# A change to a kernel

A Trainium2 kernel in Tile for eight cores. Each change is traced through the code before it is run; then its result is given, and at the end why.

## The inputs

From the reference program:

~~~python
D_MODEL = 1024
BATCH = 1
SEQ = 1024
DEPTH = 1
SSD_EXPAND = 2
SSD_D_INNER = SSD_EXPAND * D_MODEL
SSD_HEAD_DIM = 64
SSD_N_HEADS = SSD_D_INNER // SSD_HEAD_DIM
SSD_N_GROUPS = 4
SSD_HEADS_PER_GROUP = SSD_N_HEADS // SSD_N_GROUPS
SSD_D_STATE = 128
SSD_CONV_WIDTH = 4
SSD_CHUNK = 128
SSD_CONV_DIM = SSD_D_INNER + 2 * SSD_N_GROUPS * SSD_D_STATE
DT_MIN = 1e-3
DT_MAX = 1e-1
SC_WIDTH = D_MODEL
SC_CONV_WIDTH = 3
N_BRANCHES = 2
D_FF = 2816
FFN_CONV_WIDTH = 3
EPS = 1e-6
IN_SPLIT_SIZES = (SSD_D_INNER, SSD_CONV_DIM, SSD_N_HEADS,
                  SC_WIDTH, SC_WIDTH, SC_WIDTH, N_BRANCHES * D_MODEL)
D_IN_PROJ = sum(IN_SPLIT_SIZES)
kernel_name = "hybrid_ssd_shortconv_adaln_block"
~~~

The reference program's inputs, by name, type and shape, before any split over the cores:

~~~text
x: bfloat16 [1, 1024, 1024]
c: bfloat16 [1, 1024]
ada_w: bfloat16 [1, 1024, 6144]
ada_b: bfloat16 [1, 6144]
mix_pre_g: bfloat16 [1, 1024]
mix_post_g: bfloat16 [1, 1024]
w_in: bfloat16 [1, 1024, 10272]
ssd_conv_w: bfloat16 [1, 4, 3072]
ssd_conv_b: bfloat16 [1, 3072]
ssd_dt_bias: bfloat16 [1, 32]
ssd_a_log: bfloat16 [1, 32]
ssd_d: bfloat16 [1, 32]
ssd_norm_g: bfloat16 [1, 2048]
w_ssd_out: bfloat16 [1, 2048, 1024]
sc_conv_w: bfloat16 [1, 3, 1024]
w_sc_out: bfloat16 [1, 1024, 1024]
w_o: bfloat16 [1, 1024, 1024]
ffn_pre_g: bfloat16 [1, 1024]
ffn_post_g: bfloat16 [1, 1024]
w_up: bfloat16 [1, 1024, 5632]
ffn_conv_w: bfloat16 [1, 3, 5632]
ffn_conv_b: bfloat16 [1, 5632]
w_down: bfloat16 [1, 2816, 1024]
~~~

## The kernel

This version passes the check below.

~~~python
import concourse.bass as bass
import concourse.tile as tile
from concourse import mybir
from contextlib import ExitStack
G = [list(range(8))]
BF = mybir.dt.bfloat16
F32 = mybir.dt.float32
AL = mybir.AluOpType
AF = mybir.ActivationFunctionType
MESH = ("core_a", "core_b", "hbm")
EPS = 1e-6
SYNC = mybir.DependencyInfo(mybir.DependencyClass.Sync, mybir.DependencyReason.DATA)
def input_shard_spec():
    return {"ada_w": (None, MESH, None), "c": (None, MESH)}
def kernel(tc, ins, outs):
    with ExitStack() as st:
        _body(tc, ins, outs, st)
def _body(tc, ins, outs, st):
    nc = tc.nc
    pid = nc.partition_id()
    ds = bass.ds
    nstream = [0]
    def run(g):
        for _ in g:
            pass
    open_ = st.enter_context
    ET = mybir.EngineType
    reg = ExitStack()
    reg.enter_context(tc.manual_schedule(engines={ET.PE, ET.Activation, ET.DVE, ET.Pool}))
    def exchange(dst, src, kind, pat):
        nstream[0] += 1
        with tc.collective(replica_groups=G, shared_outs=[dst], sems=1, stream="x%d" % nstream[0]) as cc:
            inc = cc.remote_dma_broadcast_einops(dst, src, remote_sem=cc.sems[0], **{kind: pat})
            cc.wait_inc(cc.sems[0], inc, acquire=[dst])
    x_in, w_in = ins["x"][0], ins["w_in"][0]
    loads = []
    def load(out, in_, depth=4):
        d = nc.sync.dma_start(out=out, in_=in_)
        if len(loads) >= depth:
            tc.add_manual_dep(d.ins, loads[-depth].ins.name, SYNC, reason="bounded load queue")
        loads.append(d)
        return d
    kp = lambda ap: ap.rearrange("(k p) n -> p k n", p=128)
    sb = lambda name, bufs=1, side=None, **kw: tc.sbuf_pool(name=name, bufs=bufs, side=side, **kw)
    pers = open_(sb("pers"))
    psm = open_(tc.psum_pool(name="psm", bufs=3))
    psf = open_(tc.psum_pool(name="psf", bufs=1))
    def mm():
        return psm.tile([128, 512], F32, name="mm")
    OB, OC, OX, OZ, OSB, OSC, OSH, OG, OD = 0, 128, 256, 512, 768, 896, 1024, 1152, 1408
    s1s = ExitStack()
    s1 = s1s.enter_context(sb("s1", side="right"))
    tmp = s1s.enter_context(sb("tmp", bufs=2, side="right"))
    mvp = s1s.enter_context(sb("mvp", bufs=4, side="right"))
    es = ExitStack()
    ea = es.enter_context(sb("early"))
    cc_ = ea.tile([128, 1], BF, name="cc_")
    nc.scalar.dma_start(out=cc_[:], in_=ins["c"].rearrange("o p -> p o"))
    adaw = ea.tile([128, 6144], BF, name="adaw")
    load(adaw[:, 0:1024], ins["ada_w"][0, :, 0:1024])
    load(adaw[:, 1024:2048], ins["ada_w"][0, :, 1024:2048])
    rows = ea.tile([96, 128], BF, name="rows")
    rowS = ea.tile([5, 512], BF, name="rowS")
    rowC = ea.tile([3, 128], BF, name="rowC")
    rowF = ea.tile([4, 704], BF, name="rowF")
    r8 = lambda ap: ap.rearrange("(a p) -> a p", p=128)
    nc.scalar.dma_start(out=rows[0:48, :], in_=r8(ins["ada_b"][0]))
    nc.scalar.dma_start(out=rows[48:56, :], in_=r8(ins["mix_pre_g"][0]))
    ident = pers.tile([128, 128], BF, name="ident")
    ones = pers.tile([128, 128], BF, name="ones")
    tri = pers.tile([128, 128], BF, name="tri")
    slow = pers.tile([128, 128], BF, name="slow")
    pair = pers.tile([128, 128], F32, name="pair")
    mh = pers.tile([128, 4], F32, name="mh")
    nc.vector.memset(ones[:], 1.0)
    nc.vector.memset(mh[:], -0.5)
    nc.gpsimd.affine_select(out=ident[:], in_=ones[:], compare_op=AL.is_equal, fill=0.0, base=0,
                            pattern=[[-1, 128]], channel_multiplier=1)
    xts = []
    for t in range(8):
        xt = ea.tile([128, 1024], BF, name="xt%d" % t)
        load(xt[:], x_in[t * 128:(t + 1) * 128, :])
        xts.append(xt)
    wso = pers.tile([128, 16, 1024], BF, name="wso")
    wup = pers.tile([128, 8, 704], BF, name="wup")
    prmG = pers.tile([128, 96], F32, name="prmG")
    prmS = pers.tile([128, 4, 5], F32, name="prmS")
    prmC = pers.tile([128, 3], F32, name="prmC")
    prmF = pers.tile([128, 6, 4], F32, name="prmF")
    mod = pers.tile([128, 48], F32, name="mod")
    a1 = pers.tile([128, 8], F32, name="a1")
    a2 = pers.tile([128, 8], F32, name="a2")
    xres = pers.tile([128, 2, 512], BF, name="xres")
    gb1 = pers.tile([128, 512], BF, name="gb1")
    gb2 = pers.tile([128, 512], BF, name="gb2")
    grecv = pers.tile([128, 8, 2, 256], BF, name="grecv")
    screcv = [pers.tile([128, 8, 64], BF, name="screcv%d" % h) for h in range(2)]
    yrecv = [pers.tile([128, 8, 2, 64], BF, name="yrecv%d" % h) for h in range(2)]
    x1 = [pers.tile([128, 512], F32, name="x1_%d" % h) for h in range(2)]
    win = s1.tile([128, 8, 1412], BF, name="win")
    hT = s1.tile([128, 8, 1024], BF, name="hT")
    dtb = s1.tile([128, 4], BF, name="dtb")
    alog = s1.tile([128, 4], BF, name="alog")
    dcol0 = s1.tile([128, 2], BF, name="dcol0")
    grp = (pid // 2) * 128
    g0 = 8224
    sd = lambda out, in_: nc.sync.dma_start(out=out, in_=in_)
    keep = tc.keep_in_program_order
    pd_ = lambda out, in_: keep(nc.gpsimd.dma_start(out=out, in_=in_))
    def wload(dst, off, n):
        for hk in range(2):
            load(win[:, hk * 4:hk * 4 + 4, dst:dst + n], kp(w_in[hk * 512:hk * 512 + 512, ds(off, n)]))
    scw, scb = ins["ssd_conv_w"][0], ins["ssd_conv_b"]
    wload(OC, grp + 4608, 128)
    for dst, off, n in ((256, grp + 2048, 128), (384, grp + 2560, 128), (0, pid * 256, 256)):
        sd(rowS[0:4, dst:dst + n], scw[:, ds(off, n)])
        sd(rowS[4:5, dst:dst + n], scb[:, ds(off, n)])
    wload(OB, grp + 4096, 128)
    load(win[:, :, OD:OD + 4], kp(w_in[:, ds(pid * 4 + 5120, 4)]))
    wload(OG, pid * 128 + g0, 128)
    wload(OG + 128, pid * 128 + g0 + 1024, 128)
    sd(dtb[:], ins["ssd_dt_bias"][:, ds(pid * 4, 4)].to_broadcast([128, 4]))
    sd(alog[:], ins["ssd_a_log"][:, ds(pid * 4, 4)].to_broadcast([128, 4]))
    wload(OX, pid * 256 + 2048, 256)
    wload(OZ, pid * 256, 256)
    wload(OSC, pid * 128 + 6176, 128)
    wload(OSH, pid * 128 + 7200, 128)
    wload(OSB, pid * 128 + 5152, 128)
    for i in range(4):
        load(adaw[:, 2048 + i * 1024:3072 + i * 1024], ins["ada_w"][0, :, 2048 + i * 1024:3072 + i * 1024])
    for k in range(16):
        load(wso[:, k], ins["w_ssd_out"][0][k * 128:(k + 1) * 128, :])
    def pool_loads():
        for i in range(2):
            for j in range(2):
                pd_(dcol0[i * 64:(i + 1) * 64, j:j + 1], ins["ssd_d"][:, ds(pid * 4 + 2 * j + i, 1)].to_broadcast([64, 1]))
        pd_(rows[56:64, :], r8(ins["ffn_pre_g"][0]))
        pd_(rows[64:72, :], r8(ins["mix_post_g"][0]))
        pd_(rows[72:80, :], r8(ins["ffn_post_g"][0]))
        pd_(rows[80:96, :], r8(ins["ssd_norm_g"][0]))
        pd_(rowC[:], ins["sc_conv_w"][0][:, ds(pid * 128, 128)])
        for dst, off in ((0, pid * 352), (352, pid * 352 + 2816)):
            pd_(rowF[0:3, dst:dst + 352], ins["ffn_conv_w"][0][:, ds(off, 352)])
            pd_(rowF[3:4, dst:dst + 352], ins["ffn_conv_b"][:, ds(off, 352)])
        for h in range(2):
            for d in range(2):
                pd_(xres[d * 64:(d + 1) * 64, h, :], x_in[ds(pid * 64 + h * 512, 64), d * 512:(d + 1) * 512])
    cf = ea.tile([128, 1], F32, name="cf")
    cs = ea.tile([128, 1], BF, name="cs")
    nc.scalar.activation(cf[:], cc_[:], AF.Tanh, scale=0.5)
    nc.vector.tensor_scalar(cf[:], cf[:], 0.5, 0.5, op0=AL.mult, op1=AL.add)
    nc.vector.tensor_tensor(cs[:], cf[:], cc_[:], op=AL.mult)
    def modpart(lo, hi):
        n = hi - lo
        mp = psf.tile([128, 32], F32, name="psc")
        for j in range(n):
            nc.tensor.matmul(mp[:, j:j + 1], adaw[:, (lo + j) * 128:(lo + j + 1) * 128], cs[:], start=True, stop=True)
        src = pers.tile([128, n], F32, name="msrc%d" % lo)
        dst = pers.tile([128, 8, n], F32, name="mdst%d" % lo)
        nc.vector.tensor_copy(src[:], mp[:, 0:n])
        exchange(dst[:], src[:], "repeat", "R p f -> S p R f")
        return dst
    def modsum(dst, lo, hi):
        nc.vector.tensor_reduce(mod[:, lo:hi], dst[:].rearrange("p r n -> p n r"), axis=mybir.AxisListType.X, op=AL.add)
        nc.vector.tensor_tensor(mod[:, lo:hi], mod[:, lo:hi], prmG[:, lo:hi], op=AL.add)
    m0 = modpart(0, 16)
    prt = psf.tile([128, 96], BF, name="tr")
    nc.tensor.transpose(prt[:, 0:56], rows[0:56, :], ident[0:56, 0:56])
    nc.vector.tensor_copy(prmG[:, 0:56], prt[:, 0:56])
    dgs = [ea.tile([128, 128], BF, name="dgt%d" % t) for t in range(8)]
    sss = [ea.tile([128, 1], F32, name="ss%d" % t) for t in range(8)]
    sqs = {e: ea.tile([128, 1024], BF, name="sq" + e) for e in "ad"}
    def sq(t, on_act):
        if on_act:
            nc.scalar.activation(sqs["a"][:], xts[t][:], AF.Square, scale=1.0 / 32, accum_out=sss[t][:])
        else:
            nc.vector.scalar_tensor_tensor(sqs["d"][:], xts[t][:], 1.0 / 1024, xts[t][:], op0=AL.mult, op1=AL.mult, accum_out=sss[t][:])
    def rstd(t):
        nc.vector.tensor_scalar(sss[t][:], sss[t][:], EPS, None, op0=AL.add)
        nc.gpsimd.tensor_tensor(sss[t][:], sss[t][:], mh[:, 0:1], op=AL.pow)
    def dg_(t):
        nc.vector.tensor_scalar(dgs[t][:], ident[:], sss[t][:], None, op0=AL.mult)
    def hpart(hf, kk):
        i = (hf * 8 + kk) % 6
        pt = mm() if i % 2 == 0 else psf.tile([128, 512], F32, name=("pdf", "pea", "pyst")[i // 2])
        for t in range(4):
            nc.tensor.matmul(pt[:, t * 128:(t + 1) * 128], xts[hf * 4 + t][:, kk * 128:(kk + 1) * 128], dgs[hf * 4 + t][:],
                             start=True, stop=True)
        dsth = hT[:, kk, hf * 512:(hf + 1) * 512]
        if kk % 2 == 0:
            nc.scalar.activation(dsth, pt[:], AF.Identity, scale=a1[:, kk:kk + 1], bias=mod[:, kk:kk + 1])
        else:
            nc.vector.tensor_scalar(dsth, pt[:], a1[:, kk:kk + 1], mod[:, kk:kk + 1], op0=AL.mult, op1=AL.add)
    sq(0, True)
    sq(1, False)
    rstd(0)
    sq(2, True)
    rstd(1)
    dg_(0)
    sq(3, True)
    rstd(2)
    dg_(1)
    sq(4, False)
    rstd(3)
    dg_(2)
    sq(5, True)
    dg_(3)
    modsum(m0, 0, 16)
    nc.vector.scalar_tensor_tensor(a1[:], mod[:, 8:16], 1.0, prmG[:, 48:56], op0=AL.add, op1=AL.mult)
    rstd(4)
    for kk in range(8):
        hpart(0, kk)
        if kk == 3:
            rstd(5)
        if kk == 5:
            dg_(4)
            dg_(5)
    sq(6, False)
    sq(7, True)
    rstd(6)
    rstd(7)
    dg_(6)
    dg_(7)
    nc.gpsimd.affine_select(out=tri[:], in_=ones[:], compare_op=AL.is_ge, fill=0.0, base=0,
                            pattern=[[1, 128]], channel_multiplier=-1)
    nc.gpsimd.affine_select(out=slow[:], in_=ones[:], compare_op=AL.is_ge, fill=0.0, base=-1,
                            pattern=[[-1, 128]], channel_multiplier=1)
    nc.gpsimd.memset(pair[:], 0.0)
    for b in (0, 64, -64):
        nc.gpsimd.affine_select(out=pair[:], in_=pair[:], compare_op=AL.not_equal, fill=1.0, base=b,
                                pattern=[[-1, 128]], channel_multiplier=1)
    pool_loads()
    upre = s1.tile([128, 4, 4 + 1024], BF, name="upre")
    nc.gpsimd.memset(upre[:, :, 0:4], 0.0)
    chp = s1.tile([128, 2 + 1024], BF, name="chp")
    nc.gpsimd.memset(chp[:, 0:2], 0.0)
    reg.close()
    reg.enter_context(tc.manual_schedule(engines={ET.PE, ET.Pool}))
    def params_s():
        p = psf.tile([128, 4, 8], BF, name="tr")
        for i in range(4):
            nc.tensor.transpose(p[:, i, 0:5], rowS[:, i * 128:(i + 1) * 128], ident[0:5, 0:5])
        keep(nc.vector.tensor_scalar(prmS[:], p[:, :, 0:5], 0.5, None, op0=AL.mult))
    def params_rest():
        p = psf.tile([128, 96], BF, name="tr")
        nc.tensor.transpose(p[:], rows[:], ident[0:96, 0:96])
        keep(nc.vector.tensor_copy(prmG[:, 56:96], p[:, 56:96]))
        p = psf.tile([128, 7, 4], BF, name="tr")
        for i, (o, n) in enumerate(((0, 128), (128, 128), (256, 96), (352, 128), (480, 128), (608, 96))):
            nc.tensor.transpose(p[0:n, i], rowF[:, o:o + n], ident[0:4, 0:4])
        nc.tensor.transpose(p[:, 6, 0:3], rowC[:], ident[0:3, 0:3])
        pv, fv = (x_[:, 0:6].rearrange("p (v j) c -> p v j c", v=2) for x_ in (p, prmF))
        keep(nc.vector.tensor_copy(fv[:, :, 0:2], pv[:, :, 0:2]))
        nc.vector.tensor_copy(fv[0:96, :, 2], pv[0:96, :, 2])
        nc.vector.tensor_copy(prmC[:], p[:, 6, 0:3])
    xbc = s1.tile([128, 4, 1024], BF, name="xbc")
    state = s1.tile([128, 256], F32, name="state")
    sdec = s1.tile([128, 256], F32, name="sdec")
    ct0 = s1.tile([128, 512], BF, name="ct0")
    cols = (OX, OX + 128, OB, OC)
    yT = [s1.tile([128, 2, 512], BF, name="yT%d" % h) for h in range(2)]
    scs = [s1.tile([128, 512], BF, name="scs%d" % h) for h in range(2)]
    def proj(col, n):
        p = mm()
        for k in range(8):
            (keep if k == 0 else id)(nc.tensor.matmul(p[:], win[:, k, col:col + 128], hT[:, k, n * 512:(n + 1) * 512], start=(k == 0), stop=(k == 7)))
        return p
    accs = {}
    def xhead(i, n, between=None):
        p = proj(cols[i], n)
        if between:
            between()
        o = 4 + n * 512
        nc.scalar.copy(upre[:, i, o:o + 512], p[:])
        accs[i] = tmp.tile([128, 512], BF, name="cacc")
        nc.scalar.activation(accs[i][:], p[:], AF.Identity, scale=prmS[:, i, 3:4], bias=prmS[:, i, 4:5])
        if n:
            nc.gpsimd.tensor_scalar(ct0[:], upre[:, i, o - 3:o + 509], prmS[:, i, 0:1], 1.0, op0=AL.mult, op1=AL.mult)
    def xtail(i, n):
        acc = accs.pop(i)
        o = 4 + n * 512
        def tap(k):
            if n and k == 0:
                return ct0
            t2 = tmp.tile([128, 512], BF, name="ct")
            nc.vector.tensor_scalar(t2[:], upre[:, i, o - 3 + k:o + 509 + k], prmS[:, i, k:k + 1], None, op0=AL.mult)
            return t2
        def add(t2):
            nc.vector.tensor_tensor(acc[:], acc[:], t2[:], op=AL.add)
        ta = tap(2)
        tb = tap(1)
        add(ta)
        ta = tap(0)
        add(tb)
        add(ta)
        th = tmp.tile([128, 512], BF, name="th")
        nc.scalar.activation(th[:], acc[:], AF.Tanh)
        nc.vector.scalar_tensor_tensor(xbc[:, i, n * 512:(n + 1) * 512], th[:], 1.0, acc[:], op0=AL.add, op1=AL.mult)
    def xbc_part(i, n, between=None):
        xhead(i, n, between)
        xtail(i, n)
    zs = {}
    def z_part(j, n):
        p = proj(OZ + j * 128, n)
        th = tmp.tile([128, 512], BF, name="th")
        nc.scalar.activation(th[:], p[:], AF.Tanh, scale=0.5)
        if j == 0:
            zs[n] = s1.tile([128, 2, 512], BF, name="zs")
        nc.vector.scalar_tensor_tensor(zs[n][:, j], th[:], 1.0, p[:], op0=AL.add, op1=AL.mult)
    def sc_part(n):
        p = proj(OSC, n)
        cb = tmp.tile([128, 512], BF, name="th")
        nc.scalar.copy(cb[:], p[:])
        yield
        p = proj(OSH, n)
        o = 2 + n * 512
        nc.vector.tensor_tensor(chp[:, o:o + 512], cb[:], p[:], op=AL.mult)
        yield
        acc = tmp.tile([128, 512], BF, name="cacc")
        nc.vector.tensor_scalar(acc[:], chp[:, o:o + 512], prmC[:, 2:3], None, op0=AL.mult)
        for k in range(2):
            t2 = tmp.tile([128, 512], BF, name="ct")
            s = 2 - k
            nc.vector.tensor_scalar(t2[:], chp[:, o - s:o - s + 512], prmC[:, k:k + 1], None, op0=AL.mult)
            nc.vector.tensor_tensor(acc[:], acc[:], t2[:], op=AL.add)
        p = proj(OSB, n)
        nc.vector.tensor_tensor(scs[n][:], acc[:], p[:], op=AL.mult)
        yield
        exchange(screcv[n][:], scs[n][:].rearrange("p (s t) -> p s t", s=8), "rearrange", "R p S t -> S p R t")
    gts = ea.tile([64, 2, 8, 256], BF, name="gts")
    dtx = s1.tile([128, 8, 4], F32, name="dtx")
    def gates(c):
        pg = mm()
        for k in range(8):
            nc.tensor.matmul(pg[:, 0:260], hT[:, k, c * 128:(c + 1) * 128], win[:, k, OG:OG + 260], start=(k == 0), stop=(k == 7))
        for b in range(2):
            nc.scalar.activation(gts[:, c // 4, 2 * (c % 4) + b], pg[b * 64:(b + 1) * 64, 0:256], AF.Tanh, scale=0.5)
        nc.scalar.copy(dtx[:, c], pg[:, 256:260])
    w32 = lambda n: s1.tile([128, 32], F32, name=n)
    ab, e1, dt, adt, hdt, hdw = (w32(n) for n in ("ab", "e1", "dt", "adt", "hdt", "hdw"))
    dec = s1.tile([128, 64], F32, name="dec")
    adtb = s1.tile([128, 32], BF, name="adtb")
    aex = s1.tile([128, 4], F32, name="aex")
    dcol = s1.tile([128, 2], F32, name="dcol")
    dgD = s1.tile([128, 2, 128], BF, name="dgD")
    def dt_chain_a():
        dtxf = dtx[:].rearrange("p c h -> p (c h)")
        (nc.vector.tensor_tensor(dtx[:], dtx[:], dtb[:].unsqueeze(1).to_broadcast([128, 8, 4]), op=AL.add))
        nc.vector.tensor_scalar(ab[:], dtxf, -1.0, None, op0=AL.mult)
        nc.vector.tensor_tensor(ab[:], ab[:], dtxf, op=AL.max)
        nc.scalar.activation(e1[:], ab[:], AF.Exp, scale=-1.0)
        nc.scalar.activation(e1[:], e1[:], AF.Ln, bias=1.0)
        nc.vector.scalar_tensor_tensor(dt[:], dtxf, 0.0, e1[:], op0=AL.max, op1=AL.add)
        dt3 = dt[:].rearrange("p (c h) -> p c h", h=4)
        nc.vector.tensor_tensor(adt[:].rearrange("p (c h) -> p c h", h=4), dt3,
                                aex[:].unsqueeze(1).to_broadcast([128, 8, 4]), op=AL.mult)
        nc.vector.tensor_copy(adtb[:], adt[:])
    def dt_chain_b():
        pd = psf.tile([128, 64], F32, name="psc")
        nc.tensor.matmul(pd[:, 0:32], slow[:], adtb[:], start=True, stop=True)
        nc.tensor.matmul(pd[:, 32:64], ones[:], adtb[:], start=True, stop=True)
        nc.scalar.activation(dec[:], pd[:], AF.Exp)
        nc.vector.tensor_scalar(hdt[:], dt[:], 0.5, None, op0=AL.mult)
        nc.vector.tensor_tensor(hdw[:], hdt[:], dec[:, 0:32], op=AL.mult)
        keep(nc.vector.tensor_scalar(dcol[:], dcol0[:], 0.5, None, op0=AL.mult))
        for j in range(2):
            nc.vector.tensor_scalar(dgD[:, j], ident[:], dcol[:, j:j + 1], None, op0=AL.mult)
    stbs, pre = {}, {}
    mvt = {}
    def cpre(c):
        cs_ = slice(c * 128, (c + 1) * 128)
        h4 = slice(c * 4, c * 4 + 4)
        mv = mvt[c][:].rearrange("p h l -> p (h l)")
        mT = tmp.tile([128, 4, 128], BF, name="mT")
        pdf = psf.tile([128, 512], F32, name="pdf")
        nc.tensor.matmul(pdf[:], slow[:], mv, start=True, stop=True)
        nc.scalar.activation(mT[:].rearrange("p h l -> p (h l)"), pdf[:], AF.Exp)
        psc = psf.tile([128, 128], F32, name="psc")
        nc.tensor.matmul(psc[:], xbc[:, 2, cs_], xbc[:, 3, cs_], start=True, stop=True)
        cea = None
        if c > 0:
            cea = tmp.tile([128, 4, 128], BF, name="cea")
            pea = psf.tile([128, 512], F32, name="pea")
            nc.tensor.matmul(pea[:], ones[:], mv, start=True, stop=True)
            nc.scalar.activation(cea[:].rearrange("p h l -> p (h l)"), pea[:], AF.Exp)
        sm = tmp.tile([128, 128], BF, name="sm")
        nc.vector.tensor_tensor(sm[:], psc[:], tri[:], op=AL.mult)
        nc.vector.tensor_tensor(mT[:], mT[:], sm[:].unsqueeze(1).to_broadcast([128, 4, 128]), op=AL.mult)
        pt = psf.tile([128, 3, 128], BF, name="tr")
        for i in (2, 0, 1):
            nc.tensor.transpose(pt[:, i], xbc[:, i, cs_], ident[:])
        xb = tmp.tile([128, 3, 128], BF, name="xb")
        nc.scalar.copy(xb[:], pt[:])
        xdt = tmp.tile([128, 4, 64], BF, name="xdt")
        xdw = tmp.tile([128, 4, 64], BF, name="xdw")
        xh = xb[:, 0:2].rearrange("p a (b c) -> p (a b) c", c=64)
        if c < 7:
            nc.gpsimd.tensor_tensor(xdw[:], xh, hdw[:, h4].unsqueeze(2).to_broadcast([128, 4, 64]), op=AL.mult)
        nc.gpsimd.tensor_tensor(xdt[:], xh, hdt[:, h4].unsqueeze(2).to_broadcast([128, 4, 64]), op=AL.mult)
        if c > 0:
            nc.vector.tensor_tensor(cea[:], cea[:], xbc[:, 3, cs_].unsqueeze(1).to_broadcast([128, 4, 128]), op=AL.mult)
        pre[c] = (mT, cea, xb, xdt, xdw)
    def cpost(c):
        n, i4 = c // 4, c % 4
        cs_ = slice(c * 128, (c + 1) * 128)
        ls = slice(i4 * 128, (i4 + 1) * 128)
        mT, cea, xb, xdt, xdw = pre.pop(c)
        pyst = psf.tile([128, 512], F32, name="pyst")
        py = pyst[:, 0:256].rearrange("p (a b) -> p a b", a=2)
        pst = pyst[:, 256:512]
        if c < 7:
            nc.tensor.matmul(pst, xb[:, 2], xdw[:].rearrange("p h c -> p (h c)"), start=True, stop=True)
        for h in range(4):
            if h % 2 == 0:
                nc.tensor.matmul(py[:, h // 2], dgD[:, h // 2], xbc[:, h // 2, cs_], start=True, stop=False)
            o = py[(h % 2) * 64:(h % 2) * 64 + 64, h // 2]
            nc.tensor.matmul(o, xdt[:, h], mT[:, h], start=False, stop=(c == 0))
            if c > 0:
                nc.tensor.matmul(o, stbs[c][:, h * 64:(h + 1) * 64], cea[:, h], start=False, stop=True)
        if c < 7:
            if c == 0:
                nc.vector.tensor_copy(state[:], pst)
            else:
                nc.vector.tensor_tensor(state[:], sdec[:], pst, op=AL.add)
            stbs[c + 1] = tmp.tile([128, 256], BF, name="stb")
            nc.gpsimd.tensor_copy(stbs[c + 1][:], state[:])
            if c < 6:
                nc.gpsimd.tensor_tensor(sdec[:].rearrange("p (h c) -> p h c", c=64), state[:].rearrange("p (h c) -> p h c", c=64),
                                        dec[:, 36 + c * 4:40 + c * 4].unsqueeze(2).to_broadcast([128, 4, 64]), op=AL.mult)
        nc.vector.tensor_tensor(yT[n][:, :, ls], py, zs[n][:, :, ls], op=AL.mult)
        if i4 == 3:
            exchange(yrecv[n][:], yT[n][:].rearrange("p c (s t) -> p c s t", s=8), "rearrange", "R p c S t -> S p R c t")
    def pairsum(s, name):
        p = psf.tile([128, 1], F32, name="psc")
        nc.tensor.matmul(p[:], pair[:], s[:], start=True, stop=True)
        r = L.tile([128, 1], F32, name=name)
        nc.vector.tensor_scalar(r[:], p[:], EPS, None, op0=AL.add)
        nc.gpsimd.tensor_tensor(r[:], r[:], mh[:, 0:1], op=AL.pow)
        return r
    r4 = lambda ap: ap.rearrange("p (r f) -> p r f", f=128)
    def s4_sc(th):
        p = mm()
        for r in range(8):
            for d in range(2):
                nc.tensor.matmul(p[d * 64:(d + 1) * 64, :], screcv[th][:, r], wsc[:, r, d * 512:(d + 1) * 512], start=(r == 0), stop=(r == 7))
        ysc = L.tile([128, 512], BF, name="ysc")
        nc.vector.scalar_tensor_tensor(r4(ysc[:]), grecv[:, 0:4, th, 128:256], 1.0, r4(p[:]), op0=AL.add, op1=AL.mult)
        return ysc
    def s4(th, ysc):
        yf = yrecv[th][:].rearrange("p r c t -> p (r c) t")
        sq = L.tile([128, 16, 64], BF, name="sq4")
        yg = L.tile([128, 16, 64], BF, name="yg")
        nc.scalar.activation(sq[:], yf, AF.Square)
        def gain(g):
            nc.gpsimd.tensor_tensor(yg[:, g * 4:g * 4 + 4], yf[:, g * 4:g * 4 + 4],
                                    prmG[:, 80 + g * 4:84 + g * 4].unsqueeze(2).to_broadcast([128, 4, 64]), op=AL.mult)
        gain(0)
        gain(1)
        yield
        pq = psf.tile([128, 4], F32, name="psc")
        for g in range(4):
            for k in range(4):
                for d in range(2):
                    nc.tensor.matmul(pq[d * 64:(d + 1) * 64, g:g + 1], sq[:, g * 4 + k], ones[:, 0:1], start=(k == 0), stop=(k == 3))
        rg = L.tile([128, 4], F32, name="rg")
        nc.vector.tensor_scalar(rg[:], pq[:], 1.0 / 512, EPS, op0=AL.mult, op1=AL.add)
        nc.gpsimd.tensor_tensor(rg[:], rg[:], mh[:, 0:4], op=AL.pow)
        gain(2)
        gain(3)
        acc = L.tile([128, 512], F32, name="acc")
        for g in range(4):
            yield
            p = mm()
            for k in range(4):
                for d in range(2):
                    nc.tensor.matmul(p[d * 64:(d + 1) * 64, :], yg[:, g * 4 + k], wso[:, g * 4 + k, d * 512:(d + 1) * 512],
                                     start=(k == 0), stop=(k == 3))
            if g == 0:
                nc.scalar.activation(acc[:], p[:], AF.Copy, scale=rg[:, 0:1])
            else:
                nc.vector.scalar_tensor_tensor(acc[:], p[:], rg[:, g:g + 1], acc[:], op0=AL.mult, op1=AL.add)
        mix = L.tile([128, 512], BF, name="mix")
        nc.vector.scalar_tensor_tensor(r4(mix[:]), grecv[:, 0:4, th, 0:128], 1.0, r4(acc[:]), op0=AL.add, op1=AL.mult)
        nc.vector.tensor_tensor(mix[:], mix[:], ysc[th][:], op=AL.add)
        yield
        pt = psm.tile([128, 4, 128], BF, name="mm")
        for j in range(4):
            nc.tensor.transpose(pt[:, j], mix[:, j * 128:(j + 1) * 128], ident[:])
        mixT = L.tile([128, 4, 128], BF, name="mixT")
        nc.scalar.copy(mixT[:], pt[:])
        yield
        pm = mm()
        for k in range(8):
            for d in range(2):
                nc.tensor.matmul(pm[d * 64:(d + 1) * 64, :], mixT[:, k % 4, (k // 4) * 64:(k // 4) * 64 + 64],
                                 wo[:, k, d * 512:(d + 1) * 512], start=(k == 0), stop=(k == 7))
        s2 = L.tile([128, 1], F32, name="s2")
        junk = L.tile([128, 512], F32, name="acc")
        nc.scalar.activation(junk[:], pm[:], AF.Square, scale=0.5 / 32, accum_out=s2[:])
        yield
        r2 = pairsum(s2, "r2")
        s3 = L.tile([128, 1], F32, name="s3")
        nc.vector.scalar_tensor_tensor(x1[th][:], pm[:], r2[:], gb1[:], op0=AL.mult, op1=AL.mult)
        nc.vector.tensor_tensor(x1[th][:], x1[th][:], xres[:, th], op=AL.add)
        junk = L.tile([128, 512], F32, name="acc")
        nc.scalar.activation(junk[:], x1[th][:], AF.Square, scale=1.0 / 32, accum_out=s3[:])
        yield
        r3 = pairsum(s3, "r3")
        xn = L.tile([128, 512], BF, name="mix")
        nc.vector.tensor_scalar(xn[:], x1[th][:], r3[:], None, op0=AL.mult)
        yield
        h2s = L.tile([128, 8, 64], BF, name="h2s")
        pts = [psm.tile([128, 2, 128], BF, name="mm") for _ in range(2)]
        for j in range(4):
            nc.tensor.transpose(pts[j // 2][:, j % 2], xn[:, j * 128:(j + 1) * 128], ident[:])
        for j in range(4):
            for d in range(2):
                kk = d * 4 + j
                o, i_ = h2s[:, kk], pts[j // 2][:, j % 2, d * 64:(d + 1) * 64]
                if j < 2:
                    nc.scalar.activation(o, i_, AF.Identity, scale=a2[:, kk:kk + 1], bias=mod[:, 24 + kk:25 + kk])
                else:
                    nc.vector.tensor_scalar(o, i_, a2[:, kk:kk + 1], mod[:, 24 + kk:25 + kk], op0=AL.mult, op1=AL.add)
        exchange(h2[th][:], h2s[:], "repeat", "R p a b -> S p a R b")
    def mvs(c):
        mvt[c] = mvp.tile([128, 4, 128], BF, name="mv")
        nc.gpsimd.tensor_tensor(mvt[c][:], tri[:].unsqueeze(1).to_broadcast([128, 4, 128]),
                                adt[:, c * 4:c * 4 + 4].unsqueeze(2).to_broadcast([128, 4, 128]), op=AL.mult)
    xbc_part(3, 0, params_s)
    for kk in range(8):
        hpart(1, kk)
    for c in range(8):
        gates(c)
        if c == 1:
            keep(nc.scalar.activation(aex[:], alog[:], AF.Exp))
            keep(nc.vector.tensor_scalar(aex[:], aex[:], -1.0, None, op0=AL.mult))
    dt_chain_a()
    xbc_part(2, 0)
    m1 = modpart(16, 48)
    for c in range(2):
        mvs(c)
    exchange(grecv[0:64], gts[:], "rearrange", "R p h S f -> S p R h f")
    for c in range(2, 4):
        mvs(c)
    xbc_part(0, 0)
    dt_chain_b()
    xbc_part(1, 0)
    z_part(0, 0)
    z_part(1, 0)
    sc = sc_part(0)
    next(sc)
    cpre(0)
    xhead(3, 1)
    params_rest()
    cpre(1)
    xtail(3, 1)
    cpost(0)
    next(sc)
    xhead(2, 1)
    cpre(2)
    xtail(2, 1)
    cpost(1)
    run(sc)
    xhead(0, 1)
    cpre(3)
    xtail(0, 1)
    cpost(2)
    xhead(1, 1)
    cpost(3)
    xtail(1, 1)
    modsum(m1, 16, 48)
    nc.vector.scalar_tensor_tensor(a2[:], mod[:, 32:40], 1.0, prmG[:, 56:64], op0=AL.add, op1=AL.mult)
    gv = pers.tile([128, 16], F32, name="gv")
    nc.vector.scalar_tensor_tensor(gv[:, 0:8], mod[:, 16:24], 0.5, prmG[:, 64:72], op0=AL.mult, op1=AL.mult)
    nc.vector.tensor_tensor(gv[:, 8:16], mod[:, 40:48], prmG[:, 72:80], op=AL.mult)
    es.close()
    L = open_(sb("mid", reuse_waits="tile"))
    wsc = L.tile([128, 8, 1024], BF, name="wsc")
    wo = L.tile([128, 8, 1024], BF, name="wo")
    h2 = [L.tile([128, 8, 8, 64], BF, name="h2_0"), None]
    for k in range(8):
        load(wsc[:, k], ins["w_sc_out"][0][k * 128:(k + 1) * 128, :])
    keep(sd(grecv[64:128, 0:4], grecv[0:64, 4:8]))
    for k in range(8):
        load(wo[:, k], ins["w_o"][0][k * 128:(k + 1) * 128, :])
    for dst, off in ((0, pid * 352), (352, pid * 352 + 2816)):
        for q in range(4):
            load(wup[:, 2 * q:2 * q + 2, dst:dst + 352], kp(ins["w_up"][0][q * 256:q * 256 + 256, ds(off, 352)]))
    mvs(4)
    mvs(5)
    z_part(0, 1)
    z_part(1, 1)
    ysc = {}
    m = s4(0, ysc)
    next(m)
    cpre(4)
    next(m)
    next(m)
    next(m)
    dgb = h2[0][:].rearrange("p a b c -> p (a b c)").rearrange("p (i k c) -> p i k c", k=4, c=128)
    for i in range(4):
        nc.vector.tensor_tensor(dgb[:, i], ident[:].unsqueeze(1).to_broadcast([128, 4, 128]),
                                gv[:, i * 4:i * 4 + 4].unsqueeze(2).to_broadcast([128, 4, 128]), op=AL.mult)
    cpre(5)
    cpost(4)
    next(m)
    ysc[0] = s4_sc(0)
    next(m)
    mvs(6)
    mvs(7)
    sc = sc_part(1)
    next(sc)
    next(m)
    cpre(6)
    next(m)
    for i, gb in enumerate((gb1, gb2)):
        pb = mm()
        for d in range(2):
            nc.tensor.matmul(pb[d * 64:(d + 1) * 64, :], ones[:, 0:64], dgb[:, i * 2 + d].rearrange("p k c -> p (k c)"), start=True, stop=True)
        nc.scalar.copy(gb[:], pb[:])
    cpost(5)
    next(m)
    cpre(7)
    cpost(6)
    next(sc)
    next(m)
    cpost(7)
    next(sc)
    m1 = s4(1, ysc)
    next(m1)
    run(m)
    run(sc)
    next(m1)
    next(m1)
    s1s.close()
    reg.close()
    open_(tc.manual_schedule(engines={ET.PE, ET.Pool, ET.Activation, ET.DVE}))
    ff = open_(sb("ffn", side="right", reuse_waits="tile"))
    ft = open_(sb("ft", bufs=2, side="right", reuse_waits="tile"))
    wd = ff.tile([128, 2, 8, 1024], BF, name="wd")
    ups = [[ff.tile([128, 2 + 1024], BF, name="up%d%d" % (v, j)) for j in range(3)] for v in range(2)]
    h2[1] = ff.tile([128, 8, 8, 64], BF, name="h2_1")
    for v in range(2):
        for j in range(3):
            nc.gpsimd.memset(ups[v][j][:, 0:2], 0.0)
    JN = ((0, 128), (1, 128), (2, 96))
    for j in range(2):
        for r in range(8):
            load(wd[:, j, r], ins["w_down"][0][r * 352 + j * 128:r * 352 + j * 128 + 128, :], depth=2)
    fr = [[ff.tile([128, 8, 64], BF, name="fr%d%d" % (t, j)) for j in range(3)] for t in range(2)]
    def ffn_up(th, j):
        n = JN[j][1]
        o = th * 512
        acs = []
        def conv(v):
            for k in (1, 0):
                t2 = ft.tile([128, 512], BF, name="ft2")
                if k == 0:
                    nc.gpsimd.tensor_scalar(t2[0:n, :], ups[v][j][0:n, o + k:o + k + 512], prmF[0:n, v * 3 + j, k:k + 1], 1.0, op0=AL.mult, op1=AL.mult)
                else:
                    nc.vector.tensor_scalar(t2[0:n, :], ups[v][j][0:n, o + k:o + k + 512], prmF[0:n, v * 3 + j, k:k + 1], None, op0=AL.mult)
                nc.vector.tensor_tensor(acs[v][0:n, :], acs[v][0:n, :], t2[0:n, :], op=AL.add)
        for v in range(2):
            if v:
                yield
            col = v * 352 + j * 128
            pi = v * 3 + j
            up = ups[v][j]
            ac = ft.tile([128, 512], BF, name="ac%d" % v)
            acs.append(ac)
            p = mm()
            for k in range(8):
                nc.tensor.matmul(p[0:n, :], wup[:, k, col:col + n], h2[th][:, k].rearrange("p r t -> p (r t)"),
                                 start=(k == 0), stop=(k == 7))
            nc.scalar.copy(up[0:n, 2 + o:2 + o + 512], p[0:n, :])
            nc.scalar.activation(ac[0:n, :], p[0:n, :], AF.Identity, scale=prmF[0:n, pi, 2:3], bias=prmF[0:n, pi, 3:4])
            conv(v)
            if v:
                sg = ft.tile([128, 512], BF, name="sg")
                nc.scalar.activation(sg[0:n, :], acs[0][0:n, :], AF.Silu)
        dst = fAs[th][j][0:n, :]
        nc.vector.tensor_tensor(dst, sg[0:n, :], ac[0:n, :], op=AL.mult)
        exchange(fr[th][j][0:n], dst.rearrange("p (s t) -> p s t", s=8), "rearrange", "R p S t -> S p R t")
    pos = {}
    def down(th, js):
        if 0 in js:
            pos[th] = psf.tile([128, 512], F32, name=("pdf", "pea")[th])
        po = pos[th]
        for j in js:
            n = JN[j][1]
            for r in range(8):
                lh = fr[th][j][0:n, r]
                for d in range(2):
                    rh = wd[:, j, r, d * 512:(d + 1) * 512] if j < 2 else wso[0:96, r, d * 512:(d + 1) * 512]
                    nc.tensor.matmul(po[d * 64:(d + 1) * 64, :], lh, rh, start=(j == 0 and r == 0), stop=(j == 2 and r == 7))
    def final(th):
        po = pos[th]
        s5 = L.tile([128, 1], F32, name="s2")
        junk = L.tile([128, 512], F32, name="acc")
        nc.scalar.activation(junk[:], po[:], AF.Square, scale=1.0 / 32, accum_out=s5[:])
        yield
        r5 = pairsum(s5, "r2")
        t5 = L.tile([128, 512], F32, name="acc")
        ob = L.tile([128, 512], BF, name="mix")
        nc.vector.scalar_tensor_tensor(t5[:], po[:], r5[:], gb2[:], op0=AL.mult, op1=AL.mult)
        nc.vector.tensor_tensor(ob[:], t5[:], x1[th][:], op=AL.add)
        oall = wso[:, 8 + 4 * th:12 + 4 * th].rearrange("p a (b f) -> p (a b) f", f=512)
        for d in range(2):
            exchange(oall[d * 64:(d + 1) * 64], ob[d * 64:(d + 1) * 64], "repeat", "R p f -> S p R f")
            sd(outs[0][0][th * 512:(th + 1) * 512, d * 512:(d + 1) * 512].rearrange("(r t) f -> t r f", t=64),
               oall[d * 64:(d + 1) * 64])
    fAs = [[ff.tile([128, 512], BF, name="f%d%d" % (t, j)) for j in range(3)] for t in range(2)]
    m = m1
    u = ffn_up(0, 0)
    next(u)
    next(m)
    run(u)
    ysc[1] = s4_sc(1)
    next(m)
    next(m)
    u = ffn_up(0, 1)
    next(u)
    next(m)
    run(u)
    next(m)
    for r in range(8):
        load(wso[0:96, r], ins["w_down"][0][r * 352 + 256:r * 352 + 352, :], depth=2)
    u = ffn_up(0, 2)
    next(u)
    next(m)
    run(u)
    down(0, (0,))
    next(m)
    down(0, (1,))
    run(m)
    down(0, (2,))
    f0 = final(0)
    next(f0)
    run(ffn_up(1, 0))
    run(f0)
    run(ffn_up(1, 1))
    run(ffn_up(1, 2))
    down(1, (0, 1))
    down(1, (2,))
    f1 = final(1)
    next(f1)
    run(f1)
~~~

## The check

Each version is built for the chip and then run in the instruction-level simulator with its race detector on. The run must end, and the outputs must be finite and agree with the reference within bounds. A version can fail by a data race, a semaphore race, a deadlock, NaN or inf, wrong values, a read of memory that it has not written, or a refusal by the build. The simulator fills memory that was never written with NaN and refuses most reads of bytes that still belong to an earlier tile. Tile gives a tile its slot at its first write; tiles of one tag take their slots in the order in which the code first writes them, while other ready work may be reordered; a deadlock over slots is found when the kernel is built.

## Change 1, to the kernel above

~~~diff
--- before.py
+++ after.py
@@ -497,11 +497,11 @@
         s2 = L.tile([128, 1], F32, name="s2")
         junk = L.tile([128, 512], F32, name="acc")
         nc.scalar.activation(junk[:], pm[:], AF.Square, scale=0.5 / 32, accum_out=s2[:])
+        nc.vector.tensor_tensor(x1[th][:], pm[:], gb1[:], op=AL.mult)
         yield
         r2 = pairsum(s2, "r2")
         s3 = L.tile([128, 1], F32, name="s3")
-        nc.vector.scalar_tensor_tensor(x1[th][:], pm[:], r2[:], gb1[:], op0=AL.mult, op1=AL.mult)
-        nc.vector.tensor_tensor(x1[th][:], x1[th][:], xres[:, th], op=AL.add)
+        nc.vector.scalar_tensor_tensor(x1[th][:], x1[th][:], r2[:], xres[:, th], op0=AL.mult, op1=AL.add)
         junk = L.tile([128, 512], F32, name="acc")
         nc.scalar.activation(junk[:], x1[th][:], AF.Square, scale=1.0 / 32, accum_out=s3[:])
         yield
@@ -625,10 +625,11 @@
     next(sc)
     next(m)
     cpost(7)
-    next(sc)
     m1 = s4(1, ysc)
     next(m1)
     run(m)
+    next(sc)
+    next(m1)
     run(sc)
     next(m1)
     next(m1)
@@ -661,8 +662,6 @@
                     nc.vector.tensor_scalar(t2[0:n, :], ups[v][j][0:n, o + k:o + k + 512], prmF[0:n, v * 3 + j, k:k + 1], None, op0=AL.mult)
                 nc.vector.tensor_tensor(acs[v][0:n, :], acs[v][0:n, :], t2[0:n, :], op=AL.add)
         for v in range(2):
-            if v:
-                yield
             col = v * 352 + j * 128
             pi = v * 3 + j
             up = ups[v][j]
@@ -674,10 +673,13 @@
                                  start=(k == 0), stop=(k == 7))
             nc.scalar.copy(up[0:n, 2 + o:2 + o + 512], p[0:n, :])
             nc.scalar.activation(ac[0:n, :], p[0:n, :], AF.Identity, scale=prmF[0:n, pi, 2:3], bias=prmF[0:n, pi, 3:4])
+            yield
             conv(v)
             if v:
                 sg = ft.tile([128, 512], BF, name="sg")
                 nc.scalar.activation(sg[0:n, :], acs[0][0:n, :], AF.Silu)
+            else:
+                yield
         dst = fAs[th][j][0:n, :]
         nc.vector.tensor_tensor(dst, sg[0:n, :], ac[0:n, :], op=AL.mult)
         exchange(fr[th][j][0:n], dst.rearrange("p (s t) -> p s t", s=8), "rearrange", "R p S t -> S p R t")
@@ -698,12 +700,13 @@
         s5 = L.tile([128, 1], F32, name="s2")
         junk = L.tile([128, 512], F32, name="acc")
         nc.scalar.activation(junk[:], po[:], AF.Square, scale=1.0 / 32, accum_out=s5[:])
+        t5 = L.tile([128, 512], F32, name="acc")
+        nc.vector.tensor_tensor(t5[:], po[:], gb2[:], op=AL.mult)
         yield
         r5 = pairsum(s5, "r2")
-        t5 = L.tile([128, 512], F32, name="acc")
         ob = L.tile([128, 512], BF, name="mix")
-        nc.vector.scalar_tensor_tensor(t5[:], po[:], r5[:], gb2[:], op0=AL.mult, op1=AL.mult)
-        nc.vector.tensor_tensor(ob[:], t5[:], x1[th][:], op=AL.add)
+        nc.vector.scalar_tensor_tensor(ob[:], t5[:], r5[:], x1[th][:], op0=AL.mult, op1=AL.add)
+        yield
         oall = wso[:, 8 + 4 * th:12 + 4 * th].rearrange("p a (b f) -> p (a b) f", f=512)
         for d in range(2):
             exchange(oall[d * 64:(d + 1) * 64], ob[d * 64:(d + 1) * 64], "repeat", "R p f -> S p R f")
@@ -713,35 +716,44 @@
     m = m1
     u = ffn_up(0, 0)
     next(u)
-    next(m)
+    next(u)
+    next(m)
+    next(u)
     run(u)
     ysc[1] = s4_sc(1)
     next(m)
-    next(m)
     u = ffn_up(0, 1)
     next(u)
     next(m)
-    run(u)
+    next(u)
     next(m)
     for r in range(8):
         load(wso[0:96, r], ins["w_down"][0][r * 352 + 256:r * 352 + 352, :], depth=2)
+    next(u)
+    next(m)
+    run(u)
     u = ffn_up(0, 2)
     next(u)
     next(m)
+    next(u)
+    next(u)
+    run(m)
     run(u)
     down(0, (0,))
-    next(m)
     down(0, (1,))
-    run(m)
+    run(ffn_up(1, 0))
+    run(ffn_up(1, 1))
     down(0, (2,))
     f0 = final(0)
+    u = ffn_up(1, 2)
+    next(u)
     next(f0)
-    run(ffn_up(1, 0))
+    next(u)
+    next(u)
+    next(f0)
+    run(u)
     run(f0)
-    run(ffn_up(1, 1))
-    run(ffn_up(1, 2))
     down(1, (0, 1))
     down(1, (2,))
     f1 = final(1)
-    next(f1)
     run(f1)
~~~

### Trace

1. The hunks, in order.
 - s4, after `pm`: adds `nc.vector.tensor_tensor(x1[th][:], pm[:], gb1[:], op=AL.mult)` before a `yield`; the later pair of ops becomes one `scalar_tensor_tensor` on `x1`, `r2`, `xres`. It touches a PSUM tile of tag "mm", `x1`, `gb1`.
 - Main, after `cpost(7)`: the third `next(sc)` moves behind `run(m)`, and one more `next(m1)` is placed before `run(sc)`.
 - `ffn_up`: the yields move; there are now three (tags "ac0", "ac1", "ft2", "sg", "mm").
 - `final`: `t5 = po*gb2` moves before the yield, `ob` becomes one op, and a second yield is added (tags "acc", "mix").
 - Tail: reordered calls of `u`, `m`, `f0`, `f1`.

2. Legality of the new operands. The first op has one PSUM input (`pm`) and one SBUF input (`gb1`), and the Trainium skill's PSUM page allows VectorE at most one tensor input from PSUM. The fused op reads `x1[th]`, `r2` and `xres[:, th]`, all in SBUF and all starting at partition 0, so no quadrant differs. In `final`, `po` and `gb2` are one PSUM and one SBUF input. The shapes are [128, 512] throughout. Legality closes.

3. Who writes `gb1` before the moved read? In the earlier code the read followed the yield; now it precedes it. The yields of `s4` need a count. The first is after `gain(1)`. Numbers 2 to 5 stand at the head of g=0, 1, 2, 3. Number 6 follows `nc.vector.tensor_tensor(mix[:], mix[:], ysc[th][:], op=AL.add)`. Number 7 follows `mixT`. Number 8 follows the Square of `pm`, and now also the new multiply by `gb1`.

4. The calls for `m = s4(0, ysc)`, run by hand:
 - Call 1 is directly after creation; `cpre(4)` follows.
 - Calls 2, 3, 4 stand before `dgb`. They stop at the heads of g=0, g=1, g=2.
 - Call 5 is after `cpost(4)`; it stops at the head of g=3. Then `ysc[0] = s4_sc(0)`.
 - Call 6 does g=3 and `mix`, which needs `ysc[0]`; it is there, which confirms the count.
 - Call 7 is after `next(sc)`: transposes and `mixT`.
 - Call 8 is after `cpre(6)`: `pm`, the Square, and the new `x1[0] = pm * gb1`.
 - Only then comes `for i, gb in enumerate((gb1, gb2)):` with `nc.scalar.copy(gb[:], pb[:])`.
 - `cpost(5)`, then call 9 with `pairsum`.

5. Does another line write `gb1` earlier? `gb1 = pers.tile([128, 512], BF, name="gb1")` only names it. No load, memset, exchange or copy before the loop has `gb1` as its output; the `nc.scalar.copy(gb[:], pb[:])` is the only writer. In the earlier text the read was in call 9, after the loop, so it was covered. In this version it is in call 8, before it.

6. Can scheduling put the copy ahead of the read? Dependencies are recorded from the order in which the instructions are traced. The read is traced first, so the later copy is a write after read and must wait for the multiply, not the reverse. At that point `manual_schedule(engines={ET.PE, ET.Pool})` is active, so DVE and ACT may be reordered, but only among independent work; this pair is dependent in the wrong direction. The bytes of `gb1` therefore belong to a tile that has never been written. A tile gets its slot at its first write, so the read finds either unwritten memory (NaN in the simulator) or bytes that this tile does not own. The read is certain on every schedule and on every core, since nothing depends on `pid`.

7. `gb2` in `final`: written in the same loop, and `final(0)` is traced far later. No fault.

8. `sc_part(1)`: its three yields are taken by `next(sc)` after `mvs(7)`, by the one after `cpost(6)`, and by the moved one after `run(m)`; `run(sc)` does the exchange. The moved part uses `win`, `hT`, `chp`, all before `s1s.close()`. Its order is intact.

9. `m1`: before `s1s.close()` it gets calls 1, 2, 3, 4. In the tail, call 5 stands after `u`'s second `next`; then `ysc[1] = s4_sc(1)`, then call 6 reads `ysc[1]`. Calls 7 and 8 follow. The loads into `wso[0:96, r]` for r 0 to 7 come after g=3, so the matmul reads of `wso` are traced earlier. Calls 9 and 10 follow, then `run(m)` issues the exchange of `h2[1]`, before `ffn_up(1, 0)`. For `th=1` the `gb1` read is long after the copy, so only th=0 is hit.

10. `ffn_up`: the yields are after `ac0`, after `conv(0)`, and after `ac1`. (0,0) gets three `next` and a `run`; (0,1) three and a `run`; (0,2) three and a `run`; (1,2) three and a `run`. Each is finished before its `down` reads `fr`; `down(0, (2,))` comes after `run(u)` of (0,2). `sg` is set in the v=1 pass before `dst`. Nothing is missing.

11. `final`: "acc" in `L` has one slot; `junk` is written by the Square and read by no one, so `t5` can take its slot after it. All `s4` work is traced before `f0` starts. `ob` is written before the exchange. For `f0` the second `next` makes `ob` and `run(f0)` sends. No cycle shows.

12. Weighing. The tail reorderings close on their counts. The one fault found is the read of `gb1` in call 8 of the first half, ahead of its only writer. It lies on every schedule and comes before any output, so it should be met first as a read of memory that was not written. A builder that refuses a read of a tile without a slot would report the same fault earlier, and NaN would be its consequence if the read were let through. The forecast is a failure by an unwritten read.

Verdict before the run: it reads memory that it has not written, or goes out of bounds (chance of passing: 3 in 100).

### Result

The version read memory that it had not written, or went out of bounds.

~~~text
concourse.bass_interp.WorkerFailure: Worker process crashed during simulation: 1 (exit code 1), 2 (exit code 1), 3 (exit code 1), 4 (exit code 1), 5 (exit code 1), 6 (exit code 1), 7 (exit code 1), 8 (exit code 1)
Worker 1 raised RuntimeError: Attempt to read data for sbuf tensor gb1_170 (id: 36) accessed memory that's uninitialized
(The other workers' errors are in this exception's `raised`, and on stderr.)
~~~

## Trying a fix

Steps 4 and 5 found it: the message's gb1_170 is the tile gb1, and all eight workers crashed, with Worker 1's read printed. The copies must precede call 8 of s4(0); moving the gb loop there keeps the early multiply, while moving that multiply back would undo the change.

~~~diff
--- before.py
+++ after.py
@@ -613,5 +613,4 @@
     next(m)
     cpre(6)
-    next(m)
     for i, gb in enumerate((gb1, gb2)):
         pb = mm()
@@ -619,4 +618,5 @@
             nc.tensor.matmul(pb[d * 64:(d + 1) * 64, :], ones[:, 0:64], dgb[:, i * 2 + d].rearrange("p k c -> p (k c)"), start=True, stop=True)
         nc.scalar.copy(gb[:], pb[:])
+    next(m)
     cpost(5)
     next(m)
~~~

Each copy into gb1 and gb2 is now traced before its first reader. dgb is filled before call 5, and h2[0] is not exchanged until run(m), so the scratch stays valid. The two pb tiles are freed by their copies and pm by call 8, within the three slots of tag mm. No space is added. The remaining risk is a fault in the reordered tail that the first one hid; its counts close, so passing is likely. Chance of passing: 90 in 100.

The patched version passed the check.

The run confirms that tracing the loop before call 8 cures the fault; the patched version was not run on a chip. "The copies must precede call 8" holds for `gb1` only: `gb2` is first read in `final`. "Moving that multiply back would undo the change" is too wide: it would undo one pair of lines in `s4`, keep every other hunk, and also put the read of `gb1` behind its copy. All hunks stay; the eighth segment's `pm` matmuls now queue behind the `pb` ones.

## Why change 1 failed

Tile orders a read behind a write only where the write is traced first; a writer traced later waits for the read instead. In the passing kernel the read stood after the eighth `yield`, so it ran in the ninth call, after the loop, and waited for the copy.

On a chip (not run) the multiply would take whatever bytes lay in that SBUF space, and they would pass through `x1[0]` into the output. That follows from the code's order.

The trace in hindsight. Step 4 decided it, by counting the calls of `s4(0, ysc)` and placing the eighth just before the `gb1` loop; step 5 showed that loop to be the only writer, and step 6 that the scheduler cannot turn the pair round. Recounted, the ten yields of `s4`, the three of `ffn_up`, the three of `sc_part` and the two of `final` agree with the calls. The result settles step 6's doubt about what the read would meet: uninitialized memory, reported in Worker 1. That the other workers stopped at the same tile is likely; their messages are not printed. The patched version passed, so no second fault was hidden behind the first in this check, and the counts of steps 8 to 11 held.

To carry over. When an operation is moved ahead of a `yield` in a generator that the main code steps by hand, count the `next` calls to find where the earlier segment runs, and check that the write whose value each operand takes is traced before the moved operation, for every instance of the generator.
